# A change to a kernel

A Trainium2 kernel in Tile. Each change is traced through the code before it is run; then its result is given, and at the end why.

## The inputs

From the reference program:

~~~python
D_MODEL = 1024
BATCH = 1
SEQ = 2048
DEPTH = 1
RET_HEADS = 4
RET_DK = 64
RET_DV = 128
RET_CHUNK = 128
RET_ROPE_BASE = 10000.0
SWA_HEADS = 8
SWA_KV_HEADS = 2
SWA_HEAD_DIM = 64
SWA_GROUP = SWA_HEADS // SWA_KV_HEADS
WINDOW = 128
SWA_BLOCK = WINDOW
NUM_BUCKETS = 32
MAX_DISTANCE = 128
RET_QK = RET_HEADS * RET_DK
RET_V = RET_HEADS * RET_DV
SWA_Q = SWA_HEADS * SWA_HEAD_DIM
SWA_KV = SWA_KV_HEADS * SWA_HEAD_DIM
D_MIX = RET_V + SWA_Q
SPLIT_SIZES = (RET_QK, RET_QK, RET_V, RET_V, SWA_Q, SWA_KV, SWA_KV, SWA_Q)
D_IN = sum(SPLIT_SIZES)
NORM_EPS = 1e-6
GN_EPS = 1e-5
NEG_INF = -1e30
kernel_name = "hybrid_retention_swa_sink_layer"
_drawn_inputs = setup_inputs
def setup_inputs(seed: int = 0) -> dict:
    key = jax.random.key(seed)
    ks = jax.random.split(key, 9)
    f32 = jnp.float32
    x = jax.random.normal(ks[0], (BATCH, SEQ, D_MODEL), f32)
    norm_w = 1.0 + 0.02 * jax.random.normal(ks[1], (D_MODEL,), f32)
    w_in = jax.random.normal(ks[2], (D_MODEL, D_IN), f32) * D_MODEL ** -0.5
    ret_norm_w = 1.0 + 0.02 * jax.random.normal(ks[3], (RET_V,), f32)
    q_norm_w = 1.0 + 0.02 * jax.random.normal(ks[4], (SWA_HEAD_DIM,), f32)
    k_norm_w = 1.0 + 0.02 * jax.random.normal(ks[5], (SWA_HEAD_DIM,), f32)
    sinks = 0.5 * jax.random.normal(ks[6], (SWA_HEADS,), f32)
    rel_bias = 0.1 * jax.random.normal(ks[7], (NUM_BUCKETS, SWA_HEADS), f32)
    w_out = jax.random.normal(ks[8], (D_MIX, D_MODEL), f32) * D_MIX ** -0.5
    return {"x": x, "norm_w": norm_w, "w_in": w_in, "ret_norm_w": ret_norm_w,
            "q_norm_w": q_norm_w, "k_norm_w": k_norm_w, "sinks": sinks,
            "rel_bias": rel_bias, "w_out": w_out}
def setup_inputs(seed=0):
    import zlib
    import numpy as np
    out = dict(_drawn_inputs(seed))
    spreads = {}
    factors = {'norm_w': 3.249,
     'ret_norm_w': 7.665,
     'q_norm_w': 8.0,
     'k_norm_w': 8.0,
     'sinks': 8.0,
     'rel_bias': 8.0}
    for name, (base, spread) in spreads.items():
        noise = np.random.default_rng([zlib.crc32(name.encode()), seed]).standard_normal(out[name].shape)
        drawn = base * np.exp(spread * noise) if base else spread * noise
        out[name] = __import__('jax').numpy.asarray(drawn.astype(out[name].dtype))
    for name, factor in factors.items():
        out[name] = (out[name] * factor).astype(out[name].dtype)
    return out
~~~

## The kernel

This version passes the check below. Parts that the changes do not touch are left out, as marked.

~~~python
import bisect
import itertools
import numpy as np
import concourse.bass as bass
import concourse.tile as tile
from concourse import mybir
from concourse._compat import with_exitstack
from concourse.masks import make_identity
F32 = mybir.dt.float32
F32R = mybir.dt.float32r
I32 = mybir.dt.int32
AF = mybir.ActivationFunctionType
ALU = mybir.AluOpType
PSUM = bass.MemoryType.PSUM
DRAM = bass.MemoryType.DRAM
S, D = 2048, 1024
P = 128
NCH = S // P
NP = NCH // 2
KT = D // P
RH, RDK, RDV = 4, 64, 128
AH, KVH, HD = 8, 2, 64
GRP = AH // KVH
NEG = -1e30
NORM_EPS = 1e-6
GN_EPS = 1e-5
RSQRT_MAGIC = 1597463007.0
# ... lines 28 to 35 stand in the diff
class Turns:
    def __init__(self, many):
        groups = [range(p, min(p + many, NP)) for p in range(0, NP, many)]
        self.all = [(m, p) for step in STEPS for group in groups for m in step for p in group]
        self.at = {mp: i for i, mp in enumerate(self.all)}
        self.first = {m: min(self.at[m, p] for p in range(NP)) for m in range(1, 8)}
FOURS, THREES, TWOS = Turns(4), Turns(3), Turns(2)
OPENING = 4
# ... lines 44 to 50 stand in the diff
    def __init__(self, tag=None, shape=None, dtype=F32, name="", share=None, ap=None):
        self.tag, self.shape, self.dtype, self.name, self.share = tag, shape, dtype, name, share
        self.ap, self.left, self.end = ap, 0, 0.0
        self.writer, self.readers = None, []
    def __call__(self):
        return self.ap
class Part(Buf):
    def __init__(self, whole, of):
        super().__init__()
        self.whole, self.of = whole, of
    def __call__(self):
        return self.of(self.whole())
class Op:
    __slots__ = ("cost", "go", "bufs", "new", "due", "after", "left", "ready", "n", "end", "seen", "set", "label", "by")
class Program:
    def __init__(self, alloc, engines):
        self.ops, self.alloc, self.engines = [], alloc, engines
    def op(self, cost, go, r=(), w=(), due=0.0, table=None, label="", also=()):
        o = Op()
        o.cost, o.go, o.due, o.after, o.set, o.label = cost, go, due, [], table, label
        o.n, o.left, o.ready, o.end, o.seen, o.by = len(self.ops), 0, 0.0, 0.0, 0.0, None
        deps = set()
        for b in r:
            if b.writer is not None:
                deps.add(b.writer)
        for b in w:
            if b.writer is not None:
                deps.add(b.writer)
            deps.update(b.readers)
        for b in r:
            b.readers.append(o)
        for b in w:
            b.writer, b.readers = o, []
        o.bufs = list(dict.fromkeys((*r, *w, *also)))
        for b in o.bufs:
            b.left += 1
        o.new = [b for b in (*w, *also) if b.ap is None and b.tag]
        for d in deps:
            if d is not o:
                d.after.append(o)
                o.left += 1
        self.ops.append(o)
        return o
    def emit(self):
# ... lines 95 to 109 left out
        while done < count:
            best = None
            for e, found in avail.items():
                top = None
                base = free[e]
                for due, n, o in found[:48]:
                    if top is not None and top[0] <= base + 1e-9 and not e == "T":
                        break
                    occ, lat, shared = o.cost[e]
# ... lines 119 to 162 left out
            (s, _, _, o, wait), e = best
            occ, lat, shared = o.cost[e]
# ... lines 165 to 209 left out
            for d in o.after:
                d.left -= 1
                same = len(d.cost) == 1 and e in d.cost and e in ("T", "A", "Q") and not o.label.startswith("load")
# ... lines 213 to 225 left out
def dve(n, two=False, lat=0.08):
    return (0.067 + n / 960, 0.067 + n / 960 + lat, two)
def act(n, more=0.0):
    return (0.094 + n / 1200 + more, 0.2 + n / 1200 + more, False)
def pool(n, two=True):
    return (0.05 + n * (2.34e-3 if two else 1.08e-3), 0.13 + n * (2.34e-3 if two else 1.08e-3), True)
def both(n):
    return {"V": dve(n, True)}
def small(n=1):
    return {"V": (0.2 * n, 0.28 * n, True)}
# ... lines 236 to 238 left out
def f32(n, count):
    t = count * (n / 600 + 0.01)
    return {"T": (t, t + 0.25, False)}
def turns(count):
    t = 0.109 * count
    return {"T": (t, t + 0.25, False)}
def dma(kb, issue=0.45):
    return {"Q": (kb / 310, 2.6, issue)}
class Order:
    def __init__(self, tc):
        self.tc, self.last = tc, None
    def put(self, ins):
        if self.last is not None:
            self.tc.add_manual_dep(
                ins.ins,
                self.last.ins.name,
                mybir.DependencyInfo(mybir.DependencyClass.NoSync, mybir.DependencyReason.DATA),
                reason="order of the program",
            )
        self.last = ins
        return ins
class Engine:
    def __init__(self, order, engine):
        self.order, self.engine = order, engine
    def __getattr__(self, name):
        op = getattr(self.engine, name)
        return lambda *a, **k: self.order.put(op(*a, **k))
@with_exitstack
def layer(ctx, tc, xt, xfirst, xtok, nw, w_in, w_rn, qkw, sinks, biasg, rope, dmask, gpow, w_out, out):
    nc = tc.nc
    order = Order(tc)
    V, G, A, Q, T = (Engine(order, e) for e in (nc.vector, nc.gpsimd, nc.scalar, nc.sync, nc.tensor))
    const = ctx.enter_context(tc.tile_pool(name="const", bufs=1))
    sbuf = ctx.enter_context(tc.tile_pool(name="pool", bufs=1))
    little = ctx.enter_context(tc.tile_pool(name="small", bufs=SMALL))
    psum = ctx.enter_context(tc.tile_pool(name="psum", bufs=1, space=PSUM))
    dram = ctx.enter_context(tc.tile_pool(name="dram", bufs=1, space=DRAM))
    def alloc(b):
        if b.tag == "bank":
# ... lines 278 to 281 left out
        return little.tile(b.shape, F32, tag=b.tag, bufs=COUNTS.get(b.tag, SMALL), name=b.name)
    prog = Program(alloc, {"V": V, "G": G, "A": A, "Q": Q, "T": T})
    op = prog.op
    def kb(name, share, dtype=F32):
        return Buf("k", None, dtype, name, share)
    def hb(name):
        return Buf("h", None, F32, name)
    def sb(name, shape):
        return Buf(name, shape, F32, name)
    def ps(share="rest", name="m"):
        return Buf("bank", None, F32, name, share)
# ... lines 293 to 297 left out
    def given(ap):
        return Buf(ap=ap)
    BESIDE = {"A": (0.4, 3.5, False)}
    def load(b, src, due, kbytes=256, to=lambda t: t, cost=None, also=(), of=lambda t: t):
        op(
            cost or dma(kbytes), lambda e: e.dma_start(to(b()), of(src())), [src], [b], due, label=f"load {b.name}",
            also=also,
        )
    def store(dst, b, due, kbytes=256, of=lambda t: t):
# ... lines 307 to 309 left out
    ident = fixed([P, P], "ident")
    nw_sb = fixed([P, KT], "nw_sb")
    wr = fixed([P, 4], "wr")
# ... lines 313 to 326 left out
    akv_rows = dram.tile([(NCH + 1) * P, 512], F32, name="aq1_dram")
    akv_dram = {c: Buf(name="aq1_dram", ap=akv_rows[(c + 1) * P : (c + 2) * P, :]) for c in range(-1, NCH)}
# ... lines 329 to 333 left out
    def rsqrt(eng, y, x, n, due, yb, xb, tag, cost=None):
# ... lines 335 to 343 left out
        for _ in range(3):
# ... lines 345 to 359 left out
    def split(raw, n, due, share, name, scale=None):
# ... lines 361 to 386 left out
    def combine(a, b, alu, n, due, place=None, share=None, name="", scale=None):
# ... lines 388 to 403 left out
    def weights(src, c0, n, scale, base, seq):
        W = {m: [None] * 4 for m in range(1, 8)}
        at = {m: base + seq.first[m] for m in W}
        col, cols = scale
        def raw(q, i, due):
# ... lines 409 to 414 left out
        def by(k):
            return (col, k) if k < cols else None
        def part(m, i, t, scale=None):
            W[m][i] = split(t, n, at[m] - 1.5 + 0.1 * i, "wh", "w", scale)
# ... lines 419 to 450 left out
    def blocks(src, base, seq, keep):
        B, held = {}, {}
# ... lines 453 to 472 left out
    def kept_blocks(base, seq):
        B = {}
        of = {
            1: lambda p: x_in(2 * p, 0), 2: lambda p: x_in(2 * p, 1), 4: lambda p: x_in(2 * p + 1, 1),
            5: lambda p: s_dram[0][p], 6: lambda p: s_dram[1][p], 7: lambda p: s_dram[2][p], 3: lambda p: s_dram[3][p],
        }
# ... lines 479 to 490 left out
    def opening():
        made = []
        for k in range(KT // 2):
            t, hi, lo = kb("x", "raw"), kb("x", "x", F32R), kb("x", "x", F32R)
            load(t, given(xfirst[k]), -4.95 + 0.1 * k)
            parts = []
# ... lines 497 to 511 left out
    turn = Buf(name="turn", ap=())
    def products(B, W, n, base, seq, sink, plus=None, opening=None):
        s, u, t, bank = {}, {}, {}, {}
        def passes(m, acc, xh, xl, cols, k, d, goes_on, parts, which):
            wh, wl = W[m][k]
            def go(e):
                for i in which:
                    a, b = ((xh, wh), (xh, wl), (xl, wh))[i]
                    e.matmul(
                        acc()[:, :n], a()[:, cols], b()[:, :n], start=(not goes_on and k == i == 0),
                        stop=(k == 3 and i == 2), skip_group_check=goes_on,
                    )
            pairs = ((parts[0], wh), (parts[0], wl), (parts[1], wh))
            reads = list(dict.fromkeys(b for i in which for b in pairs[i]))
            op(f32r(n, len(which)), go, reads, [acc, turn], d, label=f"product {m}", also=(xh, xl, wh, wl))
        for m, p in seq.all:
# ... lines 528 to 533 left out
                bank[p] = ps("first" if opening else "block", "acc")
            acc = bank[p]
# ... lines 536 to 551 left out
            def add(dst, a, acc=acc, due=d - 3):
                op(
                    {"V": dve(n)}, lambda e: e.tensor_tensor(dst()[:, :n], acc()[:, :n], a()[:, :n], ALU.add),
# ... lines 555 to 558 left out
                op(both(n), lambda e: e.tensor_tensor(dst(), dst(), a(), ALU.add), [dst, a], [dst], due, label="more")
# ... lines 560 to 585 left out
    def last_product(x, w, d, t, p):
        (xh, xl), n = x, 256
        for i in range(2):
            acc, c = ps("block", "acc"), slice(i * n, (i + 1) * n)
            for k in range(4):
                wh, wl = w[k]
                def go(e, acc=acc, c=c, wh=wh, wl=wl, k=k):
                    for j, (a, b) in enumerate(((xh, wh), (xh, wl), (xl, wh))):
                        e.matmul(
                            acc()[:, :n], a()[:, k * P : (k + 1) * P], b()[:, c], start=(k == j == 0),
                            stop=(k == 3 and j == 2),
                        )
# ... lines 598 to 600 left out
                {"V": dve(n)}, lambda e, r=r, acc=acc: e.tensor_tensor(r(), acc()[:, :n], r(), ALU.add), [acc, t], [r],
# ... lines 602 to 608 left out
    def norms(base, step):
# ... lines 610 to 620 left out
        due = base + step * NCH
        ms = sb("ms", [P, NCH])
# ... lines 623 to 638 left out
    def retention(at):
        dm = kb("dm", "ret")
        load(dm, given(dmask.rearrange("p h i -> p (h i)")), at(0) - 4)
        state = None
        st = None
        for c in range(NCH):
# ... lines 645 to 654 left out
                def go(e, rp=rp, j=j, r=r, c=c):
                    t = rp().rearrange("p (s c) -> p s c", s=2)[:, :, j * P : (j + 1) * P]
                    e.activation(t, t, AF.Copy, scale=r()[:, c : c + 1])
                op({"A": act(256, 0.09)}, go, [rp, r], [rp], due - 2, label="scale rope")
            tcos, tsin, qk = kb("tcos", "ret"), kb("tsin", "ret"), kb("qk", "ret")
            for i, t in enumerate((tcos, tsin)):
                def go(e, t=t, i=i, a=a, rp=rp):
                    h = "p (h c) -> p h c"
                    e.tensor_tensor(
                        t().rearrange(h, h=2),
                        a().rearrange(h, h=2),
                        rp().rearrange("p (s c) -> p s c", s=2)[:, i : i + 1, :].to_broadcast([P, 2, 256]),
                        ALU.mult,
                    )
                op(both(512), go, [a0, a1, rp], [t], due, label="rotary", also=(a,))
            for i, alu in enumerate((ALU.subtract, ALU.add)):
                def go(e, i=i, alu=alu, tcos=tcos, tsin=tsin, qk=qk):
                    r = "p (h a f) -> p h a f"
                    x, y = (tcos, tsin) if i == 0 else (tsin, tcos)
                    e.tensor_tensor(
                        qk().rearrange("p (a b f) -> p a b f", b=2, f=32)[:, :, i, :],
                        x().rearrange(r, h=2, f=32)[:, 0],
                        y().rearrange(r, h=2, f=32)[:, 1],
                        alu,
                    )
                op(both(256), go, [tcos, tsin], [qk], due + 0.1, label="rotary sum")
            pt, qkT = ps(), kb("qkT", "ret")
            def go(e, pt=pt, qk=qk):
                for i in range(4):
                    e.transpose(pt()[:, i * P : (i + 1) * P], qk()[:, i * P : (i + 1) * P], ident())
            op(turns(4), go, [qk, ident], [pt], due + 0.2, "small", label="turn qk")
            op({"A": act(512)}, lambda e, pt=pt, qkT=qkT: e.activation(qkT(), pt(), AF.Copy), [pt], [qkT], due + 0.3,
               label="qkT")
            halves = (slice(0, 64), slice(64, 128))
# ... lines 689 to 712 stand in the diff
                    {"V": dve(256)},
                    lambda e, sT=sTs[i], pro=pros[i], i=i: e.tensor_tensor(
                        sT(), pro()[:, 256:512], dm()[:, i * 256 : (i + 1) * 256], ALU.mult
                    ),
                    [pros[i], dm], [sTs[i]], due + 0.5, label="decay",
                )
            def go(e, pros=pros, sTs=sTs, v=v, c=c):
                for pr in range(2):
                    for i in range(2):
                        h, s = 2 * pr + i, slice(pr * P, (pr + 1) * P)
                        e.matmul(
                            pros[i]()[:, s], sTs[i]()[:, s], v()[:, h * P : (h + 1) * P], start=(c == 0 and pr == 0),
                            stop=(pr == 1), skip_group_check=True,
                        )
            op(
                f32(P, 4), go, [*sTs, v0, v1], pros, due + 0.6, "small",
                label="outputs", also=(v,),
            )
            if c < NCH - 1:
                pkv, new = ps(), hb("state")
                def go(e, pkv=pkv, qk=qk, v=v):
                    for h in range(RH):
                        r = slice((h % 2) * 64, (h % 2) * 64 + 64)
                        e.matmul(
                            pkv()[r, (h // 2) * P : (h // 2 + 1) * P], qk()[:, 256 + h * 64 : 256 + (h + 1) * 64],
                            v()[:, h * P : (h + 1) * P], start=True, stop=True,
                        )
                op(f32(P, 2.5), go, [qk, v0, v1], [pkv], due - 1.0, "columns", label="update", also=(v,))
                if c == 0:
                    op(
                        {"V": dve(256)}, lambda e, new=new, pkv=pkv: e.tensor_copy(new(), pkv()[:, 0:256]),
# ... lines 744 to 746 left out
                    def go(e, new=new, pkv=pkv, state=state):
                        for pr in range(2):
                            s = slice(pr * P, (pr + 1) * P)
                            e.scalar_tensor_tensor(
                                new()[:, s], state()[:, s], gp()[:, pr : pr + 1], pkv()[:, s],
                                op0=ALU.mult, op1=ALU.add,
                            )
                    op({"V": (0.52, 0.6, False)}, go, [pkv, state, gp], [new], due + 0.6, label="state")
                state = new
            ro = kb("ro", "ret")
            for i in range(2):
                def go(e, ro=ro, pro=pros[i], i=i):
                    by = "p (a b d) -> p a b d"
                    e.activation(
                        ro().rearrange(by, a=2, b=2)[:, :, i, :], pro()[:, 0:256].rearrange("p (a d) -> p a d", a=2), AF.Copy
                    )
# ... lines 763 to 766 left out
            def go(e, st=st, ro=ro, c=c):
                for h in range(RH):
                    e.bn_stats(st()[:, c % NORMED, h, :], ro()[:, h * P : (h + 1) * P])
# ... lines 770 to 772 left out
    def group_norm(st, ros, due):
# ... lines 774 to 776 left out
        for go, r, w in (
# ... lines 778 to 781 left out
            (
                lambda e: e.tensor_scalar(vsum(), vsum(), 1.0 / RDV, GN_EPS, op0=ALU.mult, op1=ALU.add),
                [vsum], [vsum],
            ),
            (lambda e: e.tensor_tensor(vsum(), vsum(), mdif(), ALU.add), [vsum, mdif], [vsum]),
        ):
            op(small(), go, r, w, due, label="group norm")
        rsqrt("V", rg, vsum, n, due, rg, vsum, "rgn")
        op(
            small(), lambda e: e.scalar_tensor_tensor(nmu(), msum(), -0.5, rg(), op0=ALU.mult, op1=ALU.mult),
            [msum, rg], [nmu], due, label="group norm",
        )
        for c, ro in ros:
            def go(e, ro=ro, c=c):
                for h in range(RH):
                    hs, k = slice(h * P, (h + 1) * P), c % NORMED * RH + h
                    e.activation(ro()[:, hs], ro()[:, hs], AF.Identity, scale=rg()[:, k : k + 1], bias=nmu()[:, k : k + 1])
            op({"A": (1.55, 1.65, False)}, go, [ro, rg, nmu], [ro], due + 0.5, label="normalise")
            store(ro_dram[c], ro, due + 0.6)
    def window(at):
        nsnk = fixed([P, AH], "nsnk")
        op(small(), lambda e: e.tensor_scalar(nsnk(), snk(), -1.0, None, op0=ALU.mult), [snk], [nsnk], at(0) - 4)
        op(
            small(),
            lambda e: e.scalar_tensor_tensor(wqk(), wq()[:, 0, :], -(HD**-0.5), wq()[:, 1, :], op0=ALU.mult, op1=ALU.mult),
            [wq], [wqk], at(0) - 4,
        )
        bias_t = [[], []]
# ... lines 810 to 823 stand in the diff
            a, b = kb("aq", "att"), sb("akv", [P, P])
            load(a, aq_dram[0][c], at(c) - 4)
            load(b, aq_dram[1][c], at(c) - 4, 64, of=lambda t: t[:, :P])
# ... lines 827 to 880 stand in the diff
               label="so")
            store(so_dram[c + k], so, due + 2.2)
    def qk_sums(p, row, col, b, due):
        c = 2 * p + row
        m, o = ((512, 0), (128, 8))[col]
        sq, hs = kb("sq", "norm"), qk_batches[p >= FIRST_PAIRS][0]
        at = 2 * (p - FIRST_PAIRS * (p >= FIRST_PAIRS)) + row
        later = due + (22 if row + col == 0 else 3)
        op({"A": act(m)}, lambda e: e.activation(sq()[:, :m], b()[:, :m], AF.Square), [b], [sq], later, label="square qk")
        op(
            {"V": dve(m)},
            lambda e: e.tensor_reduce(
                hs()[:, at, o : o + m // HD], sq()[:, :m].rearrange("p (h d) -> p h d", d=HD), mybir.AxisListType.X, ALU.add
            ),
            [sq], [hs], later, label="sum qk",
        )
        if col == 1:
            op(
                {"A": act(128, 0.09)},
                lambda e: e.activation(b()[:, 128:256], b()[:, 128:256], AF.Copy, scale=rstd_all()[:, c : c + 1]),
                [b, rstd_all], [b], max(due + 1, 36), label="scale v",
            )
        store(aq_dram[col][c], b, due + 10)
    def qk_norms(i, due):
        hs, fac = qk_batches[i]
        c0, n = (0, 2 * FIRST_PAIRS) if i == 0 else (2 * FIRST_PAIRS, NCH - 2 * FIRST_PAIRS)
        flat = "p c h -> p (c h)"
        def by_token(t):
            return t()[:, c0 : c0 + n].unsqueeze(2).to_broadcast([P, n, 10])
        cost = {"G": (0.3 + n * 0.02, 0.36 + n * 0.02, True)}
        op(cost, lambda e: e.tensor_tensor(hs(), hs(), by_token(r2_all), ALU.mult), [hs, r2_all], [hs], due)
        op(
            cost, lambda e: e.tensor_scalar(hs(), hs(), 1.0, NORM_EPS, op0=ALU.mult, op1=ALU.add), [hs], [hs], due
        )
        fv, hv = (Part(t, lambda x: x.rearrange(flat)) for t in (fac, hs))
# ... lines 916 to 924 stand in the diff
            e.tensor_tensor(
                qn().rearrange(hd, d=HD), a().rearrange(hd, d=HD), fac()[:, 0:8].unsqueeze(2).to_broadcast([P, 8, HD]),
                ALU.mult,
            )
        op(both(512), go, [a, facs], [qn], due, label="qn")
        def go(e):
            for g in range(KVH):
                e.scalar_tensor_tensor(
                    kn()[:, g * HD : (g + 1) * HD], b()[:, g * HD : (g + 1) * HD], fac()[:, 8 + g : 9 + g],
                    wqk(), op0=ALU.mult, op1=ALU.mult,
                )
        op({"V": (0.4, 0.48, True)}, go, [b, facs, wqk], [kn], due, label="kn")
        pk, pq = ps(), ps()
        op(
            turns(1), lambda e: e.transpose(pk()[:, 0:P], kn(), ident()), [kn, ident], [pk], due + 0.2, "small",
            label="turn k",
        )
        def go(e):
            for i in range(4):
                e.transpose(pq()[:, i * P : (i + 1) * P], qn()[:, i * P : (i + 1) * P], ident())
        op(turns(4), go, [qn, ident], [pq], due + 0.2, "small", label="turn q")
        qT = kb("qT", "att")
        def go(e):
            b4 = ks_t().rearrange("p (b t) -> p b t", t=P)
            e.activation(
                b4[:, 1:3, :] if slot == 0 else b4[:, 0:4:3, :],
                pk()[:, 0:P].unsqueeze(1).to_broadcast([P, 2, P]), AF.Copy,
            )
        op({"A": act(256)}, go, [pk], [ks_t], due + 0.3, label="ks")
        op({"A": act(512)}, lambda e: e.activation(qT(), pq(), AF.Copy), [pq], [qT], due + 0.35, label="qT")
# ... lines 955 to 1005 stand in the diff
            pm, own = pms[g], owns[g]
            pp, pT = ps(), kb("pT", "att")
# ... lines 1008 to 1020 stand in the diff
        op(
            small(), lambda e: e.tensor_tensor(es(), nm(), nsnk(), ALU.subtract), [*nms, nsnk], [es], due + 1.2,
            label="sink", also=(nm,),
        )
        op({"A": act(8)}, lambda e: e.activation(es(), es(), AF.Exp), [es], [es], due + 1.6, "exp", label="exp sink")
        def go(e):
            e.tensor_tensor(es(), den(), es(), ALU.add)
            e.reciprocal(rden_all[c](), es())
        op(small(2), go, [es, *dens], [es, rden_all[c]], due + 1.8, label="denominator", also=(den,))
        return pTs, owns, own_parts
    mixes = {}
    def gate(n, c, due, g):
        o, pm = kb("go", "mix"), ps()
        load(o, (ro_dram, so_dram)[n][c], due - 4)
        op(
            {"A": act(512, 0.09)},
            lambda e: e.activation(g(), g(), AF.Silu, scale=rstd_all()[:, c : c + 1]),
            [g, rstd_all], [g], due - 1, "silu", label="silu",
        )
        if n == 0:
            op(
                both(512), lambda e: e.tensor_tensor(o(), o(), g(), ALU.mult), [g, o], [o], due,
                label="gate",
            )
        else:
            def go(e):
                gv = g().rearrange("p (m g d) -> p m g d", g=KVH, d=HD)
                rden = rden_all[c]().rearrange("p (m g) -> p m g", g=KVH).unsqueeze(3)
                e.tensor_tensor(gv, gv, rden.to_broadcast([P, GRP, KVH, HD]), ALU.mult)
            op(both(512), go, [g, rden_all[c]], [g], due, label="gate")
        t = o if n == 0 else g
        def go(e):
            for i in range(4):
                e.transpose(pm()[:, i * P : (i + 1) * P], t()[:, i * P : (i + 1) * P], ident())
# ... lines 1055 to 1059 left out
                {"V": dve(512)}, lambda e: e.tensor_tensor(o(), pm(), o(), ALU.mult), [pm, o], [o],
# ... lines 1061 to 1073 left out
    def residual(p, row, col, due):
        res = kb("res", "res")
# ... lines 1076 to 1083 left out
    def go(e):
        for _ in range(WARM):
            e.matmul(pw()[:, 0:256], none()[:, 0:P], none()[:, 0:256], start=True, stop=True)
# ... lines 1087 to 1089 left out
    op(
        dma(64), lambda e: e.dma_start(akv_dram[-1]()[:, 128:256], none()[:, 0:P]), [none], [akv_dram[-1]], 10,
        label="no values",
    )
    n7 = 7 * NP
    def small_loads(due):
        for t, src in ((gp, gpow), (wr, w_rn), (snk, sinks), (wq, qkw)):
            load(t, given(src), due, 16)
    small_loads(20)
    W2 = weights(w_in, 768, 512, (nw_sb, KT), 0, FOURS)
# ... lines 1100 to 1102 left out
    qk_norms(0, FOURS.first[3] + FIRST_PAIRS + 0.5)
    qk_norms(1, n7 + 0.5)
    W1 = weights(w_in, 0, 384, (nw_sb, KT), n7, TWOS)
# ... lines 1106 to 1109 left out
    W3 = weights(w_in, 1792, 512, (nw_sb, KT), 2 * n7, TWOS)
    B3 = kept_blocks(2 * n7, TWOS)
    products(B3, W3, 512, 2 * n7, TWOS, gates)
    W4 = weights(w_out, 0, 512, (wr, 4), 3 * n7, THREES)
    B4 = blocks(lambda p, q, due: mixes[p, q], 3 * n7, THREES, None)
    products(B4, W4, 512, 3 * n7, THREES, result, residual)
    prog.emit()
    layer.time = prog.time
WIN = (52.5, 5.6)
RET = (106.5, 2.8)
# ... lines 1120 to 1126 stand in the diff
    rq, rk, rv, rg, sq, sk, sv, sg = np.split(
        np.arange(2816), np.cumsum([256, 256, 512, 512, 512, 128, 128])
    )
    half = lambda a, h: a.reshape(RH, 2, 32)[:, h, :].ravel()
    pairs = lambda a: a.reshape(KVH, GRP, HD).transpose(1, 0, 2).ravel()
    return np.concatenate(
        [half(rq, 0), half(rk, 0), half(rq, 1), half(rk, 1), rv[:256], pairs(sq), sk, sv, rv[256:], rg, pairs(sg)]
    )
def _rows():
    swa = 512 + np.arange(512).reshape(KVH, GRP, HD).transpose(1, 0, 2).ravel()
    return np.concatenate([np.arange(512), swa])
def _constants():
    gamma = 1.0 - 2.0 ** (-5.0 - np.arange(RH))
    i = np.arange(P)
    inv = np.power(np.float32(10000.0), -np.arange(32, dtype=np.float32) / np.float32(32.0))
    ang = np.arange(S, dtype=np.float32)[:, None] * inv.astype(np.float32)[None, :]
    xi = gamma[None, :] ** (i[:, None] + 1.0)
    zeta = gamma[None, :] ** (P - 1.0 - i[:, None]) * RDK**-0.5
    dec = np.tile(np.concatenate([xi, zeta], axis=1), (NCH, 1))
    tab = [f(ang.astype(np.float64))[:, None, :] * dec[:, :, None] for f in (np.cos, np.sin)]
    rope = np.stack([t.reshape(NCH, P, 256) for t in tab], axis=2).astype(np.float32)
    tri = (i[None, :] >= i[:, None]).astype(np.float64)
    dmask = np.stack([tri * g ** (-float(P)) for g in gamma[[0, 2, 1, 3]]], axis=1).astype(np.float32)
    gc = gamma ** float(P)
    gpow = np.stack([np.repeat(gc[0:2], 64), np.repeat(gc[2:4], 64)], axis=1).astype(np.float32)
    return rope, dmask, gpow
def _bias_index():
    dist = np.arange(P)[:, None] + P - np.arange(2 * P)[None, :]
    n = np.maximum(dist, 0)
# ... lines 1156 to 1162 stand in the diff
    x, norm_w, w_in, ret_norm_w, q_norm_w, k_norm_w, sinks, rel_bias, w_out = (
        np.asarray(a) for a in (x, norm_w, w_in, ret_norm_w, q_norm_w, k_norm_w, sinks, rel_bias, w_out)
    )
    rope, dmask, gpow = _constants()
    idx = _bias_index()
    bias = np.where(idx[..., None] >= 0, rel_bias[np.maximum(idx, 0)], np.float32(NEG)).transpose(1, 0, 3, 2)
    by_head = lambda a, k: np.moveaxis(a.reshape(*a.shape[:k], KVH, GRP, *a.shape[k + 1 :]), k, k + 1)
    x2 = x.reshape(NCH, P, KT, P)
    given = {
        "xt": x2.transpose(0, 3, 2, 1).reshape(NCH, P, KT * P),
        "xfirst": x2[: 2 * OPENING : 2, :, : KT // 2].transpose(2, 3, 0, 1).reshape(KT // 2, P, OPENING * P),
        "xtok": x.reshape(NCH, P, D),
        "nw": norm_w.reshape(KT, P).T,
        "w_in": w_in[:, _columns()],
# ... lines 1177 to 1183 stand in the diff
        "w_out": w_out[_rows()],
    }
    nc = bacc.Bacc("TRN2", target_bir_lowering=False, num_devices=1)
    arrays, args = {}, []
    for name, shape in _SHAPES.items():
        a = np.ascontiguousarray(given[name])
        assert a.shape == shape and a.dtype == np.float32, name
        arrays[f"in_{name}"] = a
        args.append(nc.dram_tensor(f"in_{name}", shape, F32, kind="ExternalInput").ap())
    out = nc.dram_tensor("out_0", (NCH, P, D), F32, kind="ExternalOutput").ap()
# ... lines 1194 to 1196 left out
    return r.results[0]["out_0"].reshape(1, S, D)
~~~

## The check

Each version is built for the chip and then run in the instruction-level simulator with its race detector on. The run must end, and the outputs must be finite and agree with the reference within bounds. A version can fail by a data race, a semaphore race, a deadlock, NaN or inf, wrong values, a read of memory that it has not written, or a refusal by the build. The simulator fills memory that was never written with NaN and refuses most reads of bytes that still belong to an earlier tile. Tile gives a tile its slot at its first write; tiles of one tag take their slots in the order in which the code first writes them, while other ready work may be reordered; a deadlock over slots is found when the kernel is built. The race detector takes semaphore waits and drains, with what follows from them, as order. Queue order serves between TensorE's matmuls and transposes, except in the row-tile case below; on another engine it does not order a compute instruction's write after an earlier compute instruction's read, whatever the distance. It also counts as data races, when nothing orders them, two engines on one PSUM bank and 32-partition quadrant, reads included; two matmuls from different row tiles of one tiling mode into one bank and quadrant; and two Pool instructions in which different Q7 cores both read or both write the same 16 partitions, the cores being counted from each operand's start partition. A wait on an engine's compute instruction covers its earlier compute instructions. Most reads of SBUF or PSUM bytes last written under another tensor's name are refused, padding included.

## Change 1, to the kernel above

~~~diff
--- before.py
+++ after.py
@@ -28,8 +28,8 @@
 FIRST_PAIRS = 2
 NORMED = 4
 CAP = {"k": 93, "h": 6, "bank": 8}
-SMALL, COUNTS = 3, {"ms": 1, "rxt": 1, "rqk0t": 1, "rqk1t": 1, "vn": 2, "vs": 2, "va": 2}
-SHARE = {"x": 8, "raw": 38, "acc": 21, "wr": 20, "wh": 20, "att": 26, "ret": 14, "rin": 14, "gate": 4, "mix": 34, "norm": 6, "res": 6, "first": 5, "block": 3, "rest": 6}
+SMALL, COUNTS = 3, {"ms": 1, "rxt": 1, "rqk0t": 1, "rqk1t": 1}
+SHARE = {"x": 8, "raw": 38, "acc": 21, "wr": 20, "wh": 20, "att": 34, "ret": 14, "rin": 14, "gate": 4, "mix": 34, "norm": 6, "res": 6, "first": 5, "block": 3, "rest": 6}
 AHEAD_OF = {"x": 3.0, "wh": 8.0}
 AHEAD, SPARE, SPARED = 5.0, 3, ("raw", "wr")
 STEPS = ((1, 2), (6,), (5,), (7, 4), (3,))
@@ -44,7 +44,7 @@
 SEM = 0.06
 WARM = 4
 BACKLOG = 1.5
-CUTS = {"quarters": 1, "columns": 2, "both": 2}
+CUTS = {"eighths": 1, "columns": 2, "both": 2}
 ENDS = {"both": 1}
 CHANGE, SOONER, LATER, SETTLED = 0.2, 5.0, 2.0, 1.0
 class Buf:
@@ -689,24 +689,24 @@
             pros, sTs = [ps(), ps()], [hb("sT"), hb("sT")]
             def go(e, pros=pros, qkT=qkT, state=state):
                 for pr in range(2):
-                    for u, q in enumerate(halves):
+                    for u, q in enumerate(QUARTERS):
                         for i, r in enumerate(halves):
                             o = 256 + pr * P
                             e.matmul(
-                                pros[i]()[q, o : o + P], qkT()[r, o + u * 64 : o + u * 64 + 64],
+                                pros[i]()[q, o : o + P], qkT()[r, o + u * 32 : o + u * 32 + 32],
                                 qkT()[r, pr * P : (pr + 1) * P], start=True, stop=True,
                             )
                 for pr in range(2 if state else 0):
-                    for u, q in enumerate(halves):
+                    for u, q in enumerate(QUARTERS):
                         for i, r in enumerate(halves):
                             o = pr * P
                             e.matmul(
-                                pros[i]()[q, o : o + P], qkT()[r, o + u * 64 : o + u * 64 + 64], state()[r, o : o + P],
+                                pros[i]()[q, o : o + P], qkT()[r, o + u * 32 : o + u * 32 + 32], state()[r, o : o + P],
                                 start=(pr == 0), stop=False, skip_group_check=True,
                             )
             op(
                 f32(P, 2 if c == 0 else 4), go, [qkT] + ([state] if c else []), pros,
-                due + 0.4, "quarters", label="scores",
+                due + 0.4, "eighths", label="scores",
             )
             for i in range(2):
                 op(
@@ -810,14 +810,21 @@
         for k in (1, 0):
             for i in range(GRP):
                 b = kb("bias", "att")
-                load(b, given(biasg[:, k, i, :]), at(0) - 14 + 2 * i, 192, lambda t: t[:, 0:384])
+                load(b, given(biasg[:, k, i, :]), at(0) - 14 + 2 * i, 160, lambda t: t[:, 0:320])
                 op(
-                    {"A": act(384)}, lambda e, b=b: e.activation(b()[:, 0:384], b()[:, 0:384], AF.Copy, scale=-1.0),
+                    {"A": act(320)}, lambda e, b=b: e.activation(b()[:, 0:320], b()[:, 0:320], AF.Copy, scale=-1.0),
                     [b], [b], at(0) - 10 + 2 * i, label="bias",
                 )
                 bias_t[k].append(b)
         ks_t = kb("ks", "att")
         op({"G": (0.3, 0.4, True)}, lambda e: e.memset(ks_t()[:, 0:P], 0.0), [], [ks_t], at(0) - 4, label="no keys")
+        vds = []
+        for _ in range(2):
+            d = kb("vd", "att")
+            quarters = [Part(d, lambda t, r=r: t[r, :]) for r in QUARTERS]
+            for part in quarters[1:3]:
+                op({"G": (0.65, 0.75, True)}, lambda e, part=part: e.memset(part(), 0.0), [], [part], at(0) - 4, label="no vd", also=(d,))
+            vds.append((d, quarters))
         held = []
         for c in range(NCH):
             i = c >= 2 * FIRST_PAIRS
@@ -827,54 +834,52 @@
             fac = Part(qk_batches[i][1], lambda t, k=c - 2 * FIRST_PAIRS * i: t[:, k, :])
             held.append(attend(c, a, b, fac, qk_batches[i][1], at(c), bias_t[c > 0], ks_t, nsnk, held))
             if c % 2:
-                values(c - 1, held, at(c))
+                values(c - 1, held, at(c), *vds[c // 2 % 2])
                 held = []
-    def values_from(c, name, halves, due):
-        t = sb(name, [P, 2 * P])
+    def values_from(c, rows, part, whole, name, due):
+        first = c * P + rows
+        source = [akv_dram[k] for k in range(-1, NCH) if first < (k + 2) * P and first + P > (k + 1) * P]
+        src = akv_rows[first : first + P, 128:256].rearrange("(u p) d -> p u d", p=32)
+        op(
+            dma(64, 0.63), lambda e: e.dma_start(part().rearrange("p (u d) -> p u d", d=P), src), source, [part], due - 4,
+            label="load " + name, also=(whole,),
+        )
+    def values(c, held, due, d, differences):
+        n, s = kb("vn", "att"), kb("vs", "att")
         parts = []
-        for r, h in zip((L, H), halves):
-            part = Part(t, lambda t, r=r: t[r, :].rearrange("p (b d) -> p b d", b=2))
-            first = (c + 1) * P + h * 64
-            rows = akv_rows[first : first + P, 128:256].rearrange("(b p) d -> p b d", p=64)
-            source = [akv_dram[k] for k in range(-1, NCH) if first < (k + 2) * P and first + P > (k + 1) * P]
-            op(
-                dma(64, 0.63), lambda e, part=part, rows=rows: e.dma_start(part(), rows), source, [part], due - 4,
-                label="load " + name, also=(t,),
-            )
-            parts.append(part)
-        return t, parts
-    def values(c, held, due):
-        n, n_parts = values_from(c - 1, "vn", (0, 1), due)
-        s, s_parts = values_from(c, "vs", (1, 0), due)
-        d, d_parts = values_from(c, "va", (0, 2), due)
-        for r, a, b, whole in ((L, d_parts[0], n_parts[0], n), (H, d_parts[1], s_parts[1], s)):
-            op(
-                {"G": pool(256)}, lambda e, r=r, whole=whole: e.tensor_tensor(d()[r, :], d()[r, :], whole()[r, :], ALU.subtract),
-                [a, b], [a], due + 1, label="vd", also=(d, whole),
+        for k, (t, starts) in enumerate(((n, (0, 32, 64, 96)), (s, (32, 64, 96, 0)))):
+            for r, rows in zip(QUARTERS, starts):
+                parts.append(Part(t, lambda t, r=r: t[r, :]))
+                values_from(c + k, rows, parts[-1], t, t.name, due)
+        for k, (place, seen, whole) in enumerate(((differences[0], parts[0], n), (differences[3], parts[7], s))):
+            values_from(c + k, P, place, d, "vd", due)
+            op(
+                both(512), lambda e, place=place, seen=seen: e.tensor_tensor(place(), place(), seen(), ALU.subtract),
+                [place, seen], [place], due + 1, label="vd", also=(d, whole),
             )
         pavs = [ps(), ps()]
         own = held[0][1]
         def go(e):
             by = "p (i u q) -> p i u q"
             for k, whole in enumerate((n, s)):
-                for u in range(2):
+                for u in range(4):
                     for g, r in enumerate((L, H)):
                         e.matmul(
-                            pavs[k]()[r, :].rearrange(by, u=2, q=64)[:, :, u, :], whole()[:, u * P + g * 64 : u * P + g * 64 + 64],
-                            held[k][0][g]().rearrange(by, u=2, q=64)[:, :, u, :],
+                            pavs[k]()[r, :].rearrange(by, u=4, q=32)[:, :, u, :], whole()[:, u * P + g * 64 : u * P + g * 64 + 64],
+                            held[k][0][g]().rearrange(by, u=4, q=32)[:, :, u, :],
                             start=(u == 0), stop=False, skip_group_check=True,
                         )
-            for u in range(2):
-                for g, r in enumerate((L, H)):
+            for u in range(4):
+                for m, r in enumerate(QUARTERS):
                     for k, rows in enumerate((L, H)):
                         e.matmul(
-                            pavs[k]()[r, :].rearrange(by, u=2, q=64)[:, :, u, :],
-                            d()[rows, u * P + g * 64 : u * P + g * 64 + 64],
-                            own[g]()[rows, :].rearrange(by, u=2, q=64)[:, :, u, :],
+                            pavs[k]()[r, :].rearrange(by, u=4, q=32)[:, :, u, :],
+                            d()[rows, u * P + m * 32 : u * P + m * 32 + 32],
+                            own[m // 2]()[rows, :].rearrange(by, u=4, q=32)[:, :, u, :],
                             start=False, stop=True, skip_group_check=True,
                         )
-        reads = [*n_parts, *s_parts, *d_parts, *held[0][0], *held[1][0], *held[0][2], *held[1][2]]
-        op(f32(512, 3), go, reads, pavs, due + 2, "both", label="values", also=(n, s, d, *own))
+        reads = [*parts, *differences, *held[0][0], *held[1][0], *held[0][2], *held[1][2]]
+        op(f32(512, 2.5), go, reads, pavs, due + 2, "both", label="values", also=(n, s, d, *own))
         for k in range(2):
             so = kb("so", "att")
             op({"A": act(512)}, lambda e, so=so, k=k: e.activation(so(), pavs[k](), AF.Copy), [pavs[k]], [so], due + 2.1,
@@ -916,9 +921,10 @@
         rsqrt("G", fv, hv, 10 * n, due, fac, hs, f"rqk{i}", cost)
         op(cost, lambda e: e.tensor_tensor(fac(), fac(), by_token(rstd_all), ALU.mult), [fac, rstd_all], [fac], due)
     L, H = slice(0, 64), slice(64, 128)
+    QUARTERS = [slice(i * 32, i * 32 + 32) for i in range(4)]
     def attend(c, a, b, fac, facs, due, bias_t, ks_t, nsnk, held):
         slot = c % 2
-        x, first = (2, 64) if slot else (0, 0)
+        x, first = (4, 32) if slot else (0, 0)
         qn, kn = kb("qn", "att"), sb("kn", [P, P])
         hd = "p (h d) -> p h d"
         def go(e):
@@ -955,51 +961,53 @@
         nm, den, es = (sb(t, [P, AH]) for t in ("nm", "den", "es"))
         nms, dens = [], []
         pms = [kb("pm", "att") for _ in range(KVH)]
+        pls, weights_of = [ps() for _ in range(4)], {}
         for t in range(2):
-            pls = [ps(), ps()]
-            later = due + 0.5 + 0.3 * t
-            def go(e, pls=pls, t=t):
+            def go(e, t=t):
                 for j in range(2):
-                    for u, q in enumerate((L, H)):
+                    for u, q in enumerate(QUARTERS):
                         for g, r in enumerate((L, H)):
-                            o, k = (2 * t + j) * P + u * 64, slot * 256 + u * 64
+                            o = (2 * t + j) * P + u * 32
                             e.matmul(
-                                pls[g]()[q, j * 192 : j * 192 + 192], qT()[r, o : o + 64], ks_t()[r, k : k + 192],
-                                start=True, stop=True,
+                                pls[2 * t + g]()[q, j * 160 : j * 160 + 160], qT()[r, o : o + 32],
+                                ks_t()[r, slot * 256 + u * 32 : slot * 256 + u * 32 + 160], start=True, stop=True,
                             )
-            op(f32(192, 2.2), go, [qT, ks_t], pls, later, "quarters", label="logits")
-            for g in range(KVH):
-                later = due + 0.5 + 0.2 * (2 * t + g)
-                pl, lg, pm = pls[g], kb("lg", "att"), pms[g]
-                part = lambda x, t=t, g=g: x.rearrange("p (t j g) -> p t j g", t=2, j=2)[:, t, :, g]
-                nmp, denp = Part(nm, part), Part(den, part)
-                nms.append(nmp)
-                dens.append(denp)
-                def go(e, pl=pl, lg=lg, t=t, g=g):
-                    for j in range(2):
-                        i, o = 2 * t + j, slice(j * 192, j * 192 + 192)
-                        h = 2 * i + g
-                        e.tensor_tensor_reduce(
-                            lg()[:, o], pl()[:, o], bias_t[i]()[:, g * 192 : g * 192 + 192],
-                            1.0, nsnk()[:, h : h + 1], ALU.add, ALU.min, nm()[:, h : h + 1],
-                        )
-                op(
-                    {"V": (0.69, 0.82, False)}, go, [pl, nsnk, bias_t[2 * t], bias_t[2 * t + 1]], [lg, nmp],
-                    later, label="bias", also=(nm,),
-                )
-                def go(e, lg=lg):
-                    l4 = lg()[:, 0:384].rearrange("p (j b k) -> p j b k", j=2, b=3)
-                    e.tensor_tensor(l4[:, :, x, :], l4[:, :, 0, :], l4[:, :, 2, :], ALU.min)
-                op({"V": dve(128, True)}, go, [lg], [lg], later + 0.1, label="either")
-                def go(e, lg=lg, pm=pm, t=t, g=g):
-                    for j in range(2):
-                        i = 2 * t + j
-                        h = 2 * i + g
-                        e.activation(
-                            pm()[:, i * P : (i + 1) * P], lg()[:, j * 192 + first : j * 192 + first + P], AF.Exp, scale=-1.0,
-                            bias=nm()[:, h : h + 1], accum_out=den()[:, h : h + 1],
-                        )
-                op({"A": (0.78, 0.92, False)}, go, [lg, nmp], [pm, denp], later + 0.2, "exp", label="exp", also=(nm, den))
+            op(f32(160, 2), go, [qT, ks_t], pls[2 * t : 2 * t + 2], due + 0.5 + 0.3 * t, "eighths", label="logits")
+        for bank, heads in enumerate([(2 * t + j, g) for j in range(2)] for t in range(2) for g in range(2)):
+            later, n = due + 0.5 + 0.2 * bank, len(heads)
+            pl, lg = pls[bank], kb("lg", "att")
+            part = lambda x, k=bank: x[:, k // 2 * 4 + k % 2 : k // 2 * 4 + 4 : 2]
+            nmp, denp = Part(nm, part), Part(den, part)
+            nms.append(nmp)
+            dens.append(denp)
+            def go(e, pl=pl, lg=lg, heads=heads):
+                for j, (i, g) in enumerate(heads):
+                    h, o = 2 * i + g, slice(j * 160, j * 160 + 160)
+                    e.tensor_tensor_reduce(
+                        lg()[:, o], pl()[:, o], bias_t[i]()[:, g * 160 : g * 160 + 160],
+                        1.0, nsnk()[:, h : h + 1], ALU.add, ALU.min, nm()[:, h : h + 1],
+                    )
+            op(
+                {"V": (0.312 * n, 0.312 * n + 0.13, False)}, go, [pl, nsnk, *(bias_t[i] for i, _ in heads)], [lg, nmp],
+                later, label="bias", also=(nm,),
+            )
+            def go(e, lg=lg, n=n):
+                l4 = lg()[:, 0 : n * 160].rearrange("p (j b k) -> p j b k", j=n, b=5)
+                e.tensor_tensor(l4[:, :, x, :], l4[:, :, 0, :], l4[:, :, 4, :], ALU.min)
+            op({"V": dve(32 * n, True)}, go, [lg], [lg], later + 0.1, label="either")
+            out = [Part(pms[g], lambda t, i=i: t[:, i * P : (i + 1) * P]) for i, g in heads]
+            def go(e, lg=lg, heads=heads):
+                for j, (i, g) in enumerate(heads):
+                    h, o = 2 * i + g, j * 160 + first
+                    e.activation(
+                        pms[g]()[:, i * P : (i + 1) * P], lg()[:, o : o + P], AF.Exp, scale=-1.0,
+                        bias=nm()[:, h : h + 1], accum_out=den()[:, h : h + 1],
+                    )
+            op(
+                {"A": (0.39 * n, 0.39 * n + 0.14, False)}, go, [lg, nmp], [*out, denp], later + 0.2, "exp", label="exp",
+                also=(nm, den, *pms),
+            )
+            weights_of[bank] = out
         pTs, own_parts = [], []
         owns = [kb("own", "att") for _ in range(KVH)] if slot == 0 else held[0][1]
         for g in range(KVH):
@@ -1008,13 +1016,18 @@
             def go(e, pp=pp, pm=pm):
                 for j in range(GRP):
                     e.transpose(pp()[:, j * P : (j + 1) * P], pm()[:, j * P : (j + 1) * P], ident())
-            op(turns(4), go, [pm, ident], [pp], due + 1.3 + 0.3 * g, "small", label="turn weights")
+            op(
+                turns(4), go, [*weights_of[g], *weights_of[2 + g], ident], [pp], due + 1.3 + 0.3 * g, "small",
+                label="turn weights", also=(pm,),
+            )
             op({"A": act(512)}, lambda e, pT=pT, pp=pp: e.activation(pT(), pp(), AF.Copy), [pp], [pT], due + 1.4 + 0.3 * g,
                label="pT")
             r = (L, H)[slot]
             part = Part(own, lambda t, r=r: t[r, :])
             def go(e, pT=pT, part=part, r=r):
-                e.affine_select(part(), pT()[r, :], [[0, GRP], [0, 2], [1, 64]], ALU.is_ge, 0.0, base=0, channel_multiplier=-1)
+                e.affine_select(
+                    part(), pT()[r, :], [[0, GRP], [0, 4], [1, 32]], ALU.is_ge, 0.0, base=32 * slot, channel_multiplier=-1
+                )
             op({"G": (0.61, 0.7, True)}, go, [pT], [part], due + 1.5 + 0.3 * g, label="own", also=(own,))
             pTs.append(pT)
             own_parts.append(part)
@@ -1120,7 +1133,7 @@
 GATE = (150.0, 1.2)
 _SHAPES = {
     "xt": (NCH, P, KT * P), "xfirst": (KT // 2, P, OPENING * P), "xtok": (NCH, P, D), "nw": (P, KT), "w_in": (D, 2816), "w_rn": (P, 4),
-    "qkw": (P, 2, HD), "sinks": (P, AH), "biasg": (P, 2, GRP, 384), "rope": (NCH, P, 2, 256),
+    "qkw": (P, 2, HD), "sinks": (P, AH), "biasg": (P, 2, GRP, 320), "rope": (NCH, P, 2, 256),
     "dmask": (P, RH, P), "gpow": (P, 2), "w_out": (D, D),
 }
 def _columns():
@@ -1156,7 +1169,7 @@
     large = 16 + (np.log(np.maximum(n, 1) / 16.0) / np.log(8.0) * 16).astype(np.int64)
     bucket = np.where((dist >= 0) & (dist < P), np.where(n < 16, n, np.minimum(large, 31)), -1)
     first = np.where(np.arange(2 * P)[None, :] < P, -1, bucket)
-    return np.stack([np.concatenate([b[:64, :192], b[64:, 64:]]) for b in (first, bucket)])
+    return np.stack([np.concatenate([b[u : u + 32, u : u + 160] for u in range(0, P, 32)]) for b in (first, bucket)])
 def kernel(x, norm_w, w_in, ret_norm_w, q_norm_w, k_norm_w, sinks, rel_bias, w_out):
     import concourse.bacc as bacc
     from concourse.bass_utils import run_bass_kernel_spmd
@@ -1177,7 +1190,7 @@
         "w_rn": ret_norm_w.reshape(4, P).T,
         "qkw": np.broadcast_to(np.stack([q_norm_w, k_norm_w]), (P, 2, HD)),
         "sinks": np.broadcast_to(by_head(sinks, 0).ravel(), (P, AH)),
-        "biasg": by_head(bias, 2).reshape(P, 2, GRP, 384),
+        "biasg": by_head(bias, 2).reshape(P, 2, GRP, 320),
         "rope": rope,
         "dmask": dmask,
         "gpow": gpow,
~~~

### Trace

1. The hunks in order.
 - Constants: `COUNTS` loses vn, vs and va, and "att" goes from 26 to 34. `CUTS` renames "quarters" to "eighths".
 - Retention scores: two blocks of 64 rows become four of 32, into `pros`.
 - Bias: 384 columns become 320. Two `vd` buffers are cleared in their middle quarters and kept.
 - `values`: `vn` and `vs` move to "k" buffers, loaded in four quarters each. `vd` gets quarters 0 and 3 per pair, subtracted on VectorE. The matmuls use u=0..3.
 - `attend`: four `pls` banks, windows of 160 keys, `weights_of` parts, a new `affine_select` pattern.
 - Host: `_SHAPES`, `_bias_index` and the reshape go to 320.

2. Scores. `qkT()[r, o + u * 32 : o + u * 32 + 32]` is [64,32]; the output `pros[i]()[q, o : o + P]` is [32,128] at partitions 0, 32, 64, 96. Do two row tiles meet in one bank? Bank i takes only r=halves[i], so no. Accumulate bits: for c>0 the pr=0 state matmul has start=True in each of the four quadrants and clears that bank and quadrant; pr=1 then overwrites clear bits, and "outputs" adds over columns 0..255 where bits are set. The score columns 256..511 keep their data, since the Trainium skill's PSUM page says a first matmul clears bits, not data. At c=0 "outputs" starts at pr=0. Sound.

3. Are 32-column tiles legal? The TensorE page gives row and column strips in units of 32, with the column tile fixed by the output's start partition. All starts are 0/32/64/96 and K=64 starts at 0 or 64. Nothing there forbids 64 by 32.

4. Bias on the host. Block u is `b[u : u + 32, u : u + 160]` for u=0,32,64,96, giving [128,160]. After `by_head(bias, 2)` the order is (P,2,GRP,KVH,160), so 320 columns, head g at `g * 160`. The load fills `t[:, 0:320]`, the negation covers the same range, and the reader ends at 320. 160 KiB equals 128·320·4. Matches.

5. Logits. `ks_t` has blocks prev/even/even/odd of 128 columns. Slot 0, u=3 reads 96..256; slot 1, u=3 reads 352..512, so in bounds. Slot 0 writes blocks 1 and 2, slot 1 blocks 0 and 3, and block 0 is zeroed first. Bank `pls[2 * t + g]` takes only row tile g. Outputs end at column 320, inside one bank. Each t op names its own two banks as written, and the readers name `pls[bank]`.

6. Head indexing. bank=2t+g, heads (2t,g),(2t+1,g). For bank 3, h=5 and 7; `part` with k=3 gives columns 5:8:2, so 5 and 7. For bank 0, 0:4:2 gives 0 and 2. The generator yields lists in t, g order, and the list is built eagerly per step. The lambdas bind `lg`, `pl`, `heads`, `n` as defaults; `x` and `first` belong to the call.

7. "either". Of five 32-key blocks, block 0 is valid for local key > local query and block 4 for key <= query; the other carries +1e30, so min keeps the valid one. Slot 0 puts it in block 0 and exponentiates 0..127; slot 1 puts it in block 4 and exponentiates 32..159. The last slice ends at 160+32+128=320, and all of `lg` to 320 is written. For c=0 the old keys are masked, so both being masked gives exp of about -1e30, zero. The in-place min writes exactly the elements of one of the two blocks that it reads, so no shifted overlap.

8. Does "turn weights" follow all of its exp ops? It reads `weights_of[g]` and `weights_of[2 + g]`, the banks with t=0 and t=1 for g: heads i=0..3 of `pms[g]`. `also=(..., *pms)` on exp and `also=(pm,)` on the transpose keep the buffer allocated. Closed by `[*weights_of[g], *weights_of[2 + g], ident]`.

9. Values rows. For slot 0, pT partition p, block u is key u*32+p from `akv_rows` row c*128. `vn` starts 0,32,64,96 give exactly that. For slot 1, partition p is key u*32+32+p: `vs` starts 32,64,96 serve p<96, and quarter 3 starts at 0, the old key. The difference load uses `rows=P`, so row (c+k)*128+128+u*32, the new key, minus `parts[0]` or `parts[7]`. zip order makes parts[7] the partitions 96..127 of `vs`. At c=14, k=1 the last row is 15*128+128+128=2176=17*128, just inside the tile of 17 chunks. `source` covers every chunk touched; chunk -1 is zeroed in columns 128:256.

10. Is the own mask right, given that slot 1 keeps partitions 64..95? The value is 32 - p + q over 64 channels. For p<32 it is always >=0, so these weights are copied; for p=32+l it keeps l<=q. In slot 0, p>=32 gives q-p<0, zero. The extra weights at partitions 64..95 meet `vd` quarter 2, which `quarters[1:3]` cleared. They contribute finite times zero. Harmless.

11. Who writes `vd` before it is read? Quarters 1 and 2: memset over the full row, under "vd". Quarters 0 and 3: the DMA per pair, of 4·128=512 columns. The matmul reads `u * P + m * 32` up to 512. Does a later load overwrite live data? The values op reads `*differences`, so the next load of the same place is a write after those readers; two buffers alternate by `c // 2 % 2`, and `also=(d,)` holds each until the last pair. Nothing rewrites quarters 1 and 2.

12. The subtraction. It is now on VectorE: inputs and output all at partitions 0..31, then all at 96..127. The same start quadrant avoids the two-input hang that the VectorE page warns of. The pool subtractions vanish. The two memsets per `vd` write disjoint partitions 32..63 and 64..95, so no pair of Q7 cores shares bytes there.

13. Values matmuls. u=0 with start clears each half's quadrants; u=1..3 write disjoint columns with clear bits and so overwrite, setting bits on all 128·4 columns. The differences then add, with `pavs[k]` receiving only row tile k. m=0..3 uses `own[m // 2]` and columns m*32, equal to g*64 plus the half. Output [32,4,32], N=128. Every quadrant is covered.

14. Slots. vn, vs and va leave the small pool; `CAP` is unchanged, so space does not grow. "att" rises by 8 while two `vd` stay for ever and `vn`, `vs` join per pair. Fixed: 8 bias tiles (the four of `bias_t[0]` only until chunk 0 has used them), ks, 2 vd, at most 11 of 34. A pair then needs roughly own 2, pm 4, pT 4, lg, qn, qT, aq, vn, vs and so, which fits. The allocation in `emit` is left out, so whether its search ever stalls with 93 buffers is not visible. `Order.put` chains the instructions in emitted order. Several ops list the same new buffer through `also`; the earlier `values_from` did this too, with two loads per tile.

15. Other users of "quarters": both printed ones were renamed, and the lookup is left out. `QUARTERS` is set in `layer`'s body beside `L, H`, which `window` and `retention` already need.

16. Weighing. The window arithmetic, mask, bits, quadrants and writers all close. The riskiest access is slot 1's extra `own` weights against `vd`, closed by the memset of `quarters[1:3]`. What remains is the unseen slot search and builder acceptance of 64 by 32 tiles. The forecast is a pass.

Verdict before the run: it passes the check (chance of passing: 84 in 100).

### Result

The version passed the check.

## Why change 1 passed

A near version failed with a data race:

~~~text
PsumBankConflict: PSUM bank conflict (core 0): PE WRITE(m_1910) and the earlier PE WRITE(m_1910) both use PSUM bank 5, partitions 0-31, and nothing orders them: the earlier instruction is PE instruction #683 and engine PE is only synchronized with PE instructions through #669. PSUM collision: two Tensor Engine matmuls from different row tiles (stationary operands at SBUF partitions 64 and 0, tiling mode 64x32) write the same PSUM bank quadrant (partitions 0-31 and 0-31) without ordering. The PE array runs different row tiles of one tiling mode concurrently; on trn2 this is NRT error 1004 (PSUM_COLLISION) at 4 or more fp32 columns per matmul and silently wrong sums at 1-2 columns.
[cut]
~~~

From that version to this one (the hunks that bear on the fault; one other is left out):

~~~diff
--- before.py
+++ after.py
@@ -258,9 +258,4 @@
         self.last = ins
         return ins
-    def after(self, ins, other):
-        self.tc.add_manual_dep(
-            ins.ins, other.ins.name, mybir.DependencyInfo(mybir.DependencyClass.Sync, mybir.DependencyReason.DATA),
-            reason="same bank",
-        )
 class Engine:
     def __init__(self, order, engine):
@@ -967,25 +962,20 @@
         nms, dens = [], []
         pms = [kb("pm", "att") for _ in range(KVH)]
-        pls, weights_of = [ps(), ps(), ps()], {}
-        def go(e):
-            shared = {}
-            for step in range(GRP):
-                for u, q in enumerate(QUARTERS):
-                    for g, r in enumerate((L, H)):
-                        i = (step + 3 * g) % GRP
-                        bank, o = (g, i * 160) if i < 3 else (2, g * 160)
-                        ins = e.matmul(
-                            pls[bank]()[q, o : o + 160], qT()[r, i * P + u * 32 : i * P + u * 32 + 32],
-                            ks_t()[r, slot * 256 + u * 32 : slot * 256 + u * 32 + 160], start=True, stop=True,
-                        )
-                        if bank == 2 and u in shared:
-                            order.after(ins, shared[u])
-                        elif bank == 2:
-                            shared[u] = ins
-        op(f32(160, 4), go, [qT, ks_t], pls, due + 0.5, "eighths", label="logits")
-        for bank, heads in enumerate(([(i, 0) for i in range(3)], [(i, 1) for i in range(3)], [(3, 0), (3, 1)])):
+        pls, weights_of = [ps() for _ in range(4)], {}
+        for t in range(2):
+            def go(e, t=t):
+                for j in range(2):
+                    for u, q in enumerate(QUARTERS):
+                        for g, r in enumerate((L, H)):
+                            o = (2 * t + j) * P + u * 32
+                            e.matmul(
+                                pls[2 * t + g]()[q, j * 160 : j * 160 + 160], qT()[r, o : o + 32],
+                                ks_t()[r, slot * 256 + u * 32 : slot * 256 + u * 32 + 160], start=True, stop=True,
+                            )
+            op(f32(160, 2), go, [qT, ks_t], pls[2 * t : 2 * t + 2], due + 0.5 + 0.3 * t, "eighths", label="logits")
+        for bank, heads in enumerate([(2 * t + j, g) for j in range(2)] for t in range(2) for g in range(2)):
             later, n = due + 0.5 + 0.2 * bank, len(heads)
             pl, lg = pls[bank], kb("lg", "att")
-            part = lambda x, k=bank: x[:, k:6:2] if k < 2 else x[:, 6:8]
+            part = lambda x, k=bank: x[:, k // 2 * 4 + k % 2 : k // 2 * 4 + 4 : 2]
             nmp, denp = Part(nm, part), Part(den, part)
             nms.append(nmp)
~~~

The place that could most easily have broken is the logits step. With 32-query tiles, `ks_t()[r, ...]` and `qT()[r, ...]` start at partition 0 for g=0 and 64 for g=1, so the two heads are different row tiles. The array may run them at once, and queue order does not order them.

The passing version gives each (t, g) a bank of its own: `pls[2 * t + g]` with `pls ... = [ps() for _ in range(4)]`. Only row tile g writes that bank while the tile holds it.

The near version used three banks. In `bank, o = (g, i * 160) if i < 3 else (2, g * 160)` head 3 of both row tiles went to bank 2, on the same quadrant `q`. It tried to order the second after the first with `order.after(ins, shared[u])`, a Sync dependency. The message names two PE writes of one tile, m_1910, stationary operands at partitions 64 and 0, mode 64x32, partitions 0-31, with PE synchronized only through #669 while the earlier write is #683. So that dependency left no order the checker accepts; whether the builder dropped it, and why, is not shown.

The deciding rule is in the message and on the PSUM page: different row tiles may not write one bank and quadrant at the same time. `pros[i]` with `halves[i]`, and `pavs[k]` with rows k in the difference matmuls, keep it too.

On a chip. No chip run of this version is shown, and a pass in the simulator leaves that open.

The trace in hindsight. The forecast was right. Step 5 decided it: "Bank `pls[2 * t + g]` takes only row tile g."

Step 13 says "with `pavs[k]` receiving only row tile k" of the differences, and it is true of them alone. That holds for the difference matmuls, whose operands are `d()[rows, ...]`. The earlier ones use `whole()` and `held[k][0][g]()` over all 128 partitions, so `pavs[k]` also receives full-height matmuls. Those are another tiling mode; the message speaks only of row tiles of one tiling mode, and the pass shows the mix accepted in simulation.

Step 14 estimated slots without the omitted `emit`, and step 15 left the `CUTS` lookup unseen; the pass settles both for the build. Step 15's remark that `window` and `retention` already need `L, H` is not borne out by the printed code: `retention` uses its own `halves`, and `L, H` stand in `values_from`, `values` and `attend`. Step 3 rested on the absence of a ban on 64 by 32; the message's "tiling mode 64x32" shows that the simulator knows the mode.

To carry over. When matmuls are cut into row tiles, list for each PSUM bank and quadrant the start partitions of the stationary operands written there; give each row tile its own bank, and do not rely on queue order or on an added TensorE-to-TensorE dependency that the checker may not see.
